# A change to a kernel

A Trainium2 kernel in raw Bass. Each change is traced through the code before it is run; then its result is given, and at the end why.

## The inputs

From the reference program:

~~~python
D_MODEL = 1024
BATCH = 1
SEQ = 512
DEPTH = 1
MEM_LEN = 256
SSM_WIDTH = 512
SSM_GROUP = 16
SSM_GROUPS = SSM_WIDTH // SSM_GROUP
SSM_STATE = 64
SSM_DT_MIN = 1e-3
SSM_DT_MAX = 1e-1
SSM_EIG_CLIP = -1e-4
N_HEADS = 16
N_KV_HEADS = 4
HEAD_DIM = 64
GQA_GROUP = N_HEADS // N_KV_HEADS
CMP_BLOCK = 32
CMP_STRIDE = 16
CMP_HIDDEN = 256
SLC_BLOCK = 64
SLC_TOP_N = 8
WINDOW = 512
Q_BLOCK = 64
SEL_BIG = 1e9
X_HEADS = 4
X_HEAD_DIM = D_MODEL // X_HEADS
D_FF = 256 * ((8 * D_MODEL + 3 * 256 - 1) // (3 * 256))
DEEPNORM_ALPHA = (2.0 * DEPTH) ** 0.25
DEEPNORM_BETA = (8.0 * DEPTH) ** -0.25
LN_EPS = 1e-5
Q_WIDTH = N_HEADS * HEAD_DIM
KV_WIDTH = 2 * N_KV_HEADS * HEAD_DIM
IN_SPLITS = (SSM_WIDTH, Q_WIDTH, KV_WIDTH, KV_WIDTH, KV_WIDTH, 3 * N_HEADS, 2 * D_MODEL)
IN_WIDTH = sum(IN_SPLITS)
kernel_name = "hybrid_s5_nsa_deepnorm_layer"
~~~

The reference program's inputs, by name, type and shape:

~~~text
x: float32 [1, 512, 1024]
mem: float32 [1, 256, 1024]
ln_emb_g: float32 [1024]
ln_emb_b: float32 [1024]
w_in: float32 [1, 1024, 5168]
ssm_a_re: float32 [1, 32, 64]
ssm_a_im: float32 [1, 32, 64]
ssm_b_re: float32 [1, 32, 64, 16]
ssm_b_im: float32 [1, 32, 64, 16]
ssm_c_re: float32 [1, 32, 16, 64]
ssm_c_im: float32 [1, 32, 16, 64]
ssm_d: float32 [1, 512]
ssm_log_dt: float32 [1, 32]
ssm_w_glu: float32 [1, 512, 512]
ssm_b_glu: float32 [1, 512]
ssm_w_out: float32 [1, 512, 1024]
cmp_pos: float32 [1, 2, 32, 64]
cmp_w1: float32 [1, 2, 2048, 256]
cmp_b1: float32 [1, 2, 256]
cmp_w2: float32 [1, 2, 256, 64]
nsa_w_out: float32 [1, 1024, 1024]
w_out: float32 [1, 1024, 1024]
ln1_g: float32 [1, 1024]
ln1_b: float32 [1, 1024]
xattn_w_q: float32 [1, 1024, 1024]
xattn_w_kv: float32 [1, 1024, 2048]
xattn_w_o: float32 [1, 1024, 1024]
ln2_g: float32 [1, 1024]
ln2_b: float32 [1, 1024]
ffn_w_in: float32 [1, 1024, 5632]
ffn_w_out: float32 [1, 2816, 1024]
ln3_g: float32 [1, 1024]
ln3_b: float32 [1, 1024]
~~~

## The kernel

This version passes the check below. Parts that the changes do not touch are left out, as marked.

~~~python
import math
from contextlib import ExitStack
import concourse.bass as bass
from concourse import mybir
ALU = mybir.AluOpType
ACT = mybir.ActivationFunctionType
AX = mybir.AxisListType
F32 = mybir.dt.float32
F32R = mybir.dt.float32r
P = 128
D = 1024
T = 512
KT = D // P
# ... lines 14 to 18 left out
NH, NKV, HD = 16, 4, 64
# ... lines 20 to 34 left out
STAGES = [("u", 4), ("kvc", 4), ("q", 8), ("k", 4), ("gmixa", 6), ("glu", 2), ("gmixb", 2), ("sso", 4), ("v", 4),
          ("gmixc", 8), ("nsa", 8), ("wx", 16),
          ("xv", 8), ("xq", 8), ("xo", 8), ("fin", 2 * KF), ("fout", KF)]
BLOCKS = {}
UNITS = 4 * NH * 2
SCORE_BANKS = (0, 1, 6)
XSCORE_BANKS, XTURN = (2, 3, 0, 1), 3
DELTA_BANK = (6, 5)
H0_BANKS, CT_BANKS = (2, 3, 4, 5, 0, 1, 6, 7), (1, 6)
TURN, PV = 8, 10
# ... lines 45 to 50 stand in the diff
_at = 0
for _n, _c in STAGES:
    BLOCKS[_n] = _at
    _at += _c
NBLOCKS = _at
FOUR_FROM = BLOCKS["wx"] + 2
def build(nc, I, out):
# ... lines 58 to 65 left out
    wlo = [at(f"wlo{r}", [P, 1024], r * 4 * KB, F32R) for r in range(4)]
# ... lines 67 to 69 left out
    hHi = at("hHi", [P, KT, T], 40 * KB, F32R)
    hLo = at("hLo", [P, KT, T], 56 * KB, F32R)
    G = at("G", [P, 2 * KT, T], RX)
# ... lines 73 to 136 left out
    gateT = G[:, 15, :]
    VA = at("VA", [P, 4, 512], RX + 32 * KB)
    Xc = at("Xc", [P, 2, NKV + 1, T], RX + 40 * KB)
# ... lines 140 to 142 left out
    hidK = at("hidK", [P, 2, NKV, 32], RX + 97 * KB)
    hidV = at("hidV", [P, 2, NKV, 4, 32], RX + 65 * KB)
    kS = at("kS", [P, 4, T], RG + 16 * KB)
    PTr = [at(f"PTr{i}", [P, T], RX + (40 + 2 * i) * KB) for i in range(4)]
    Tc = [at(f"Tc{i}", [P, NH, 32], RX + (52 + 2 * i) * KB) for i in range(2)]
    dist = at("dist", [P, T], RX + 56 * KB)
    Sr = [at(f"Sr{i}", [P, T], RX + (64 + 2 * i) * KB) for i in range(RING)]
    kcT = at("kcT", [P, NKV, 2, 32], RX + 84 * KB)
    Vbd = at("Vbd", [P, NKV, 4, HD], RX + 88 * KB)
    PTc = [at(f"PTc{i}", [P, NKV, P], RX + (94, 96, 48, 50)[i] * KB) for i in range(4)]
# ... lines 153 to 165 left out
    xoHi = at("xoHi", [P, KT, T], RX, F32R)
# ... lines 167 to 180 left out
    with ctx:
        def sem(name):
            return ctx.enter_context(nc.semaphore(name))
        bank = [ctx.enter_context(nc.psum_tensor(f"bank{i}", [P, 512], F32)) for i in range(8)]
        w_landed = [sem(f"w_landed{r}") for r in range(4)]
        w_hi_ready, w_lo_ready, w_used = sem("w_hi_ready"), sem("w_lo_ready"), sem("w_used")
        tile_act, tile_dve = sem("tile_act"), sem("tile_dve")
# ... lines 188 to 220 left out
        score_done, max_done, exp_done, turned, turned_dve, turned_act, pv_done = (
            sem("score_done"), sem("max_done"), sem("exp_done"), sem("turned"), sem("turned_dve"),
            sem("turned_act"), sem("pv_done"))
        cscore_done, tc_ready, pc_ready, csum_ready, cturned, ptc_ready, cpv_done = (
# ... lines 225 to 230 stand in the diff
            sem("sd_ready"), sem("nrm_ready"), sem("hf_ready"))
        mem_turned, memhi_ready, memlo_ready, xv_ready = (
            sem("mem_turned"), sem("memhi_ready"), sem("memlo_ready"), sem("xv_ready"))
        xs_done, xmax_ready, xexp_done, xp_ready, xt_done, xpt_ready, xo_done, xohi_ready, xolo_ready = (
# ... lines 235 to 252 left out
        TA = {"kvc": 2, "q": 6, "k": 14, "gmixa": 18, "gmixb": 24, "gmixc": 26}
        TA_END = 34
        TD = {"sso": 2, "nsa": 10, "wx": 18, "xq": 34, "xo": 42, "fout": 50}
        GM = {"gmixa": 0, "gmixb": 6, "gmixc": 8}
        def hi_of(c):
            return whi_late[c % 4] if c >= FOUR_FROM else whi[c % 2]
        def at_step(i, times, c):
            return c if i is None else i * times + c
        @block.sync
        def _(sp_):
            for a in range(4):
                sp_.dma_start(xtok[:, a, :], I["x"][0, a * P:(a + 1) * P, :]).then_inc(x_landed[a], 16)
            def load(c, i, dst, src):
                if i is not None or c >= 4:
                    sp_.wait_ge(w_used, at_step(i, 4, c - 3))
# ... lines 268 to 336 left out
            for z in range(2):
                for e in range(2):
                    src = kvcT[64 * e:64 * e + 64, 2 * z:2 * z + 2, :]
                    dst = Xc[:, z, e:NKV:2, :]
# ... lines 341 to 347 left out
            column_tiles("gmixc", w_in, C_GM + 8 * P, tiles=(0, 1))
            sp_.wait_ge(xc_landed, 8 * 16)
            sp_.wait_ge(tile_act, TA["k"] + 4)
            for e in range(2):
                sp_.dma_start(kS[64 * e:64 * e + 64, :, :], kT[64 - 64 * e:128 - 64 * e, :, :]).then_inc(ks_landed, 16)
            column_tiles("gmixc", w_in, C_GM + 8 * P, tiles=(2, 3, 4, 5, 6, 7))
# ... lines 354 to 364 left out
            for a in range(4):
                for half in range(2):
# ... lines 367 to 370 left out
                    c = slice(512 * half, 512 * half + 512)
# ... lines 372 to 374 left out
        def _(act):
# ... lines 376 to 384 left out
            def split(c, i=None):
                act.wait_ge(w_landed[c % 4], at_step(i, 32, c // 4 * 32 + 32))
                if i is not None or c >= 2:
                    act.wait_ge(w_used, at_step(i, 4, c - 3 if c >= FOUR_FROM + 2 else c - 1))
                act.activation(hi_of(c)[:, :], wraw[c % 4][:, :], ACT.Copy).then_inc(w_hi_ready, 1)
            def split_ahead(name):
                b0 = BLOCKS[name] + 3
                with act.Fori(0, dict(STAGES)[name] // 4) as i:
                    for j in range(4):
                        split(b0 + j, i)
# ... lines 395 to 402 left out
            def deviation(n):
                act.wait_ge(var_ready, n)
                act.activation(rstd[:, :], rstd[:, :], ACT.Sqrt).then_inc(sd_ready, 1)
            def o_hi(a, g):
                a.wait_ge(pv_done, 16 * (g + 1))
                a.activation(hHi[:, 4 * (g % 2):4 * (g % 2) + 4, (3 - g // 2) * P:(4 - g // 2) * P],
                             bank[4 + g % 2][:, :].rearrange("p (k n) -> p k n", k=4), ACT.Copy).then_inc(ohi_ready, 1)
            def xo_hi(a, h):
                for dt in range(2):
                    a.wait_ge(xo_done, 2 * h + dt + 1)
                    a.activation(xoHi[:, 2 * h + dt, :], bank[6 + dt][:, :], ACT.Copy).then_inc(xohi_ready, 1)
            def h_hi(a, n, m, col):
                a.wait_ge(nrm_ready, KT * (n - 1) + m + 1)
                a.activation(hHi[:, m, :], xc[:, m, :], ACT.Identity, scale=vecT[:, col + m:col + m + 1],
# ... lines 417 to 423 left out
            for pair in range(2):
                two = slice(2 * pair, 2 * pair + 2)
# ... lines 426 to 429 left out
                split(pair)
            for k in range(KT):
# ... lines 432 to 436 left out
                act.activation(hHi[:, k, :], hF[:, k, :], ACT.Copy).then_inc(hhi_ready, 1)
            split(2)
            act.wait_ge(er_ready, 1)
            act.activation(sp["er"][:, :], sp["er"][:, :], ACT.Exp).then_inc(mag_ready, 1)
            split(3)
# ... lines 442 to 444 left out
            for ri in range(2):
                act.wait_ge(ct_turned, ri + 1)
                for q in range(2):
                    last = act.activation(Ct[64 * q:64 * q + 64, ri, :, :], bank[CT_BANKS[ri]][:, :].rearrange(
                        "p (g q c) -> p q g c", q=2, c=GC)[64 * q:64 * q + 64, q], ACT.Copy)
                last.then_inc(ct_ready, 1)
            for c in range(4, 6):
                split(c)
            act.wait_ge(w_used, BLOCKS["u"] + 4)
            for r in range(4):
                act.activation(U1[:, :, r, :], bank[2 + r][:, :].rearrange("p (g c) -> p g c", g=NG), ACT.Copy).then_inc(
                    u1_ready, 1)
            def key_tile(name, t, row, scale=None):
                c = BLOCKS[name] + t
                split(c + 2)
                act.wait_ge(w_used, c + 1)
                if scale is None:
                    act.activation(kqT[:, row + t, :], bank[t % 2][:, :], ACT.Copy).then_inc(tile_act, 1)
                else:
                    act.activation(kqT[:, row + t, :], bank[t % 2][:, :], ACT.Identity, scale=scale).then_inc(tile_act, 1)
            def gate_tile(name, t):
                c = BLOCKS[name] + t
                split(c + 2)
                act.wait_ge(w_used, c + 1)
                act.activation(G[:, GM[name] + t, :], bank[t % 2][:, :], ACT.Sigmoid).then_inc(tile_act, 1)
            for t in range(4):
                key_tile("kvc", t, 8)
            for j in range(4):
                act.wait_ge(ut_turned, j + 1)
                act.activation(UT[:, 8 * j:8 * j + 8, :], bank[2 + j][:, :].rearrange("p (g n) -> p g n", g=8),
                               ACT.Copy).then_inc(ut_ready, 1)
            for t in range(2):
                key_tile("q", t, 0, qscale[:, t:t + 1])
            for j in range(8):
                act.wait_ge(wst_turned, j + 1)
                act.activation(Wst[:, j // 4, 4 * (j % 4):4 * (j % 4) + 4, :], bank[2 + j % 4][:, :].rearrange(
                    "p (g n) -> p g n", g=4), ACT.Copy).then_inc(wst_ready, 1)
            for j in range(4):
                act.wait_ge(s_done, j + 1)
                act.activation(H[:, j // 2, 8 * (j % 2):8 * (j % 2) + 8, 1:NCH + 1], bank[2 + j][:, :].rearrange(
                    "p (g n) -> p g n", g=8), ACT.Copy).then_inc(h_loaded, 1)
# ... lines 486 to 497 left out
            for ct in range(4):
                act.wait_ge(gelu_done, ct + 1)
                act.activation(gHi[:, ct, :], gF[:, ct, :], ACT.Copy).then_inc(ghi_ready, 1)
            for t in range(4, 6):
                gate_tile("gmixa", t)
            split(BLOCKS["glu"] + 2)
            split(BLOCKS["glu"] + 3)
            act.wait_ge(vec_ready, 1)
            act.wait_ge(w_used, BLOCKS["glu"] + 2)
            for m in range(4):
                act.activation(yF[:, m, :], bank[2 + m][:, :], ACT.Sigmoid, bias=vecT[:, 64 + m:65 + m]).then_inc(glu_sig, 1)
            act.dma_start(w1[:, :, :, :], I["cmp_w1"][0].rearrange("z (r p) e -> p z r e", p=P)).then_inc(w1_landed, 16)
            for m in range(4):
                act.wait_ge(yf_ready, m + 1)
                act.activation(yHi[:, m, :], yF[:, m, :], ACT.Copy).then_inc(yhi_ready, 1)
            for t in range(2):
                gate_tile("gmixb", t)
            for b in range(4):
                split(BLOCKS["sso"] + b + 2)
            for b in range(4):
                split(BLOCKS["v"] + b + 2)
            act.wait_ge(gate_done, 1)
            for e in range(2):
                rows_e, tok = slice(64 * e, 64 * e + 3 * NH), slice(256 * e, 256 * e + 256)
                act.activation(gateT[rows_e, tok], bank[6][rows_e, tok], ACT.Sigmoid).then_inc(gate_sig, 1)
            for j in range(4):
                act.wait_ge(hidb_ready, j + 1)
                src = bank[2 + j][:, 0:NKV * NCMP].rearrange("p (h n) -> p h n", h=NKV)
                if j < 2:
                    dst = hidK[:, j, :, 0:NCMP]
                else:
                    dst, src = hidV[:, j - 2, :, :, 0:NCMP], src[:, :, None, :].to_broadcast([P, NKV, 4, NCMP])
                act.activation(dst, src, ACT.Gelu_apprx_tanh, bias=hidb[:, j:j + 1]).then_inc(hid_ready, 1)
            gate_tile("gmixc", 0)
            gate_tile("gmixc", 1)
            def compressed_exp(qi):
# ... lines 534 to 545 stand in the diff
                if u < UNITS:
                    m, br, e, qi = unit(u)
                    n, h = P * (qi + 1), 2 * m + e
# ... lines 549 to 554 stand in the diff
                    act.wait_ge(turned, v + 1)
                    if v >= 4:
                        act.wait_ge(pv_done, v - 3)
                    act.activation(PTr[v % 4][:, 0:n], bank[TURN_BANKS[v % 3]][:, 0:n], ACT.Copy).then_inc(turned_act, 1)
                if u % 16 == O_STEP and u > 16:
# ... lines 560 to 562 left out
            for stage in ("nsa", "wx"):
                if stage == "wx":
                    for j in range(4):
                        act.wait_ge(mem_turned, j + 1)
                        act.activation(memHi[:, 2 * j:2 * j + 2, :], bank[2 + j][:, :].rearrange(
                            "p (k n) -> p k n", k=2), ACT.Copy).then_inc(memhi_ready, 1)
                    for j in range(3):
                        split(BLOCKS["wx"] + 1 + j)
                    for j in range(15):
                        for m in {9: (0, 1, 2, 3), 11: (4, 5), 13: (6,)}.get(j, ()):
                            square(1, m)
                        split(BLOCKS["wx"] + 4 + j)
                    square(1, 7)
                else:
# ... lines 577 to 582 stand in the diff
            b0 = BLOCKS["xv"]
            split(b0 + 3)
            delta_square(1)
            deviation(1)
            split(b0 + 4)
            for m in range(KT):
                h_hi(act, 1, m, 16)
                if m < 4:
                    split(b0 + 5 + m)
                elif m == 5:
                    split(b0 + 9)
            split(b0 + 10)
# ... lines 595 to 605 left out
            for t in range(8):
                for m in {5: (0, 1, 2, 3), 6: (4, 5), 7: (6,)}.get(t, ()):
                    square(2, m)
                split(BLOCKS["xo"] + t + 3)
# ... lines 610 to 617 left out
            def gate_split(i, t):
                split(b0 + 2 * t + 3, i)
            def hidden_hi(i, t, which):
                act.wait_ge(sf_ready, i * 2 + (t + 3))
                act.activation(sHi[:, i * 2 + t, :], sF[which][:, :], ACT.Copy).then_inc(shi_ready, 1)
            def silu(i, t):
                split(b0 + 2 * t + 4, i)
                act.wait_ge(w_used, at_step(i, 4, b0 + 2 * t + 1))
# ... lines 626 to 638 left out
            for c in range(BLOCKS["fout"] + 3, NBLOCKS):
                split(c)
            def scale_row(a):
                act.wait_ge(rstd3_ready, a + 1)
                for half in range(1 if a < 2 else 2):
                    c = slice(512 * half, 512 * half + 512)
# ... lines 645 to 652 left out
        def _(pool):
# ... lines 654 to 666 left out
            def lo(c, i=None):
                pool.wait_ge(w_hi_ready, at_step(i, 4, c + 1))
                pool.tensor_tensor(wlo[c % 4][:, :], wraw[c % 4][:, :], hi_of(c)[:, :].bitcast(F32),
                                   ALU.subtract).then_inc(w_lo_ready, 1)
# ... lines 671 to 676 left out
            def h_lo(m, count):
# ... lines 678 to 680 left out
                pool.tensor_tensor(hLo[:, m, :], hF[:, m, :], hHi[:, m, :].bitcast(F32), ALU.subtract).then_inc(
# ... lines 682 to 694 left out
            lo_range(4, BLOCKS["gmixc"] + 2)
# ... lines 696 to 699 left out
            lo_range(BLOCKS["gmixc"] + 2, BLOCKS["nsa"] + 1)
# ... lines 701 to 716 left out
            for i, (a, half) in enumerate(SHIFTED_BY_POOL):
                c = slice(512 * half, 512 * half + 512)
# ... lines 719 to 721 left out
        def _(dve):
# ... lines 723 to 729 left out
            dve.memset(nmax[:, :], 0.0).then_inc(tile_act, 2)
            dve.memset(cmax[:, :], 0.0).then_inc(tile_dve, 2)
            dve.memset(xmax[:, :], 0.0).then_inc(sf_ready, 2)
            for h in range(NH):
                half, m = slice(64 * (h % 2), 64 * (h % 2) + 64), h // 2
# ... lines 735 to 744 left out
            def pair_variance(pair):
# ... lines 746 to 748 left out
                two = slice(2 * pair, 2 * pair + 2)
                dve.tensor_scalar(rinv[:, two], bnmv[:, two, 1], EPS, None, ALU.add).then_inc(var0_ready, 1)
            def pair_low(pair):
                two = slice(2 * pair, 2 * pair + 2)
# ... lines 753 to 835 left out
            for q in range(2):
                rows_q = slice(64 * q, 64 * q + 64)
# ... lines 838 to 888 left out
            for gp in range(0, NGP, 8):
                half = slice(gp, gp + 8)
# ... lines 891 to 913 left out
            dve.wait_ge(tile_act, TA["gmixb"] + 2)
            for t in range(KT):
                if t % 2:
                    dve.wait_ge(w_used, BLOCKS["sso"] + t // 2 + 1)
                else:
                    dve.wait_ge(sso_tile, t // 2 + 1)
                gv = G[:, t, :].rearrange("p (c j) -> p j c", j=CH)
                tt(gv, gv, bank[t % 2][:, :].rearrange("p (j c) -> p j c", j=CH), ALU.mult).then_inc(tile_dve, 1)
            dve.wait_ge(tile_dve, TD["sso"] + 8)
            for z in range(2):
                last = dve.memset(Xc[:, z, NKV, :], 0.0)
            link(last)
            dve.tensor_copy(Xc[:, :, NKV, 0:32:2], posT[:, :, :]).then_inc(pos_ready, 1)
            dve.wait_ge(w_used, BLOCKS["v"] + 4)
# ... lines 928 to 930 left out
            for j in range(4):
                dve.wait_ge(hid_done, j + 1)
                tt(hidb[:, j:j + 1], bank[2 + j][:, NKV * NCMP:NKV * NCMP + 1], vecT[:, 68 + j:69 + j], ALU.add).then_inc(
# ... lines 934 to 943 left out
            for e in range(2):
                last = dve.tensor_copy(kcT[64 * e:64 * e + 64, :, e, :], bank[6][64 * e:64 * e + 64, 0:P].rearrange(
                    "p (h n) -> p h n", h=NKV))
            last.then_inc(kc_ready, 1)
            dve.wait_ge(vc_done, 1)
            for g in range(4):
                last = dve.tensor_copy(Vbd[32 * g:32 * g + 32, :, g, :], bank[7][32 * g:32 * g + 32, 0:256].rearrange(
                    "p (h d) -> p h d", h=NKV))
            last.then_inc(vc_ready, 1)
            dve.wait_ge(dist_ready, 1)
            def o_lo(g):
                dve.wait_ge(ohi_ready, g + 1)
                dst = slice(4 * (g % 2), 4 * (g % 2) + 4), slice((3 - g // 2) * P, (4 - g // 2) * P)
                tt(hLo[:, dst[0], dst[1]], bank[4 + g % 2][:, :].rearrange("p (k n) -> p k n", k=4),
                   hHi[:, dst[0], dst[1]].bitcast(F32), ALU.subtract).then_inc(olo_ready, 1)
            def compressed_scores(qi):
# ... lines 960 to 962 left out
                t = Tc[qi % 2]
# ... lines 964 to 968 left out
                tt(t[:, :, :], t[:, :, :], slope_row[:, :, None].to_broadcast([P, NH, 32]), ALU.mult).then_inc(tc_ready, 1)
            def compressed_sums(qi):
                dve.wait_ge(pc_ready, qi + 1)
                t = Tc[qi % 2]
                link(dve.tensor_reduce(wcmp[:, :], t[:, :, :], AX.X, ALU.add))
                link(dve.tensor_scalar(wcmp[:, :], wcmp[:, :], 1e-30, None, ALU.max))
                link(dve.reciprocal(wcmp[:, :], wcmp[:, :]))
                if qi == 0:
                    dve.wait_ge(gate_ready, 1)
                link(tt(wcmp[:, :], wcmp[:, :], gates[:, 3 - qi, 0:3 * NH:3], ALU.mult))
# ... lines 979 to 985 stand in the diff
            compressed_scores(1)
            compressed_copy(0)
            compressed_sums(1)
            compressed_copy(1)
            compressed_scores(2)
# ... lines 991 to 998 stand in the diff
                    n, h = P * (qi + 1), 2 * m + e
                    dve.wait_ge(score_done, u + 1)
                    if u >= RING:
                        dve.wait_ge(turned, u - RING + 1)
# ... lines 1003 to 1013 left out
                v = u - TURN
                if 0 <= v < UNITS and v % 2 == 0:
                    n = P * (unit(v)[3] + 1)
                    dve.wait_ge(turned, v + 1)
# ... lines 1018 to 1027 stand in the diff
                    tt(mF[s][:, :], bank[s][:, :], G[:, i * 2 + (s + KT), :], ALU.mult).then_inc(tile_dve, 1)
                    dve.wait_ge(tile_dve, i * 2 + (TD["nsa"] + s + 1))
                    tt(mF[s][:, :], mF[s][:, :], G[:, i * 2 + s, :], ALU.add).then_inc(mf_ready, 1)
                    dve.wait_ge(mhi_ready, i * 2 + (s + 1))
                    tt(mLo[:, i * 2 + s, :], mF[s][:, :], mHi[:, i * 2 + s, :].bitcast(F32), ALU.subtract).then_inc(
# ... lines 1033 to 1037 left out
            def residual(n, t, c, after):
                dve.wait_ge(w_used, c + 1)
# ... lines 1040 to 1067 left out
            def normalize(n, between):
# ... lines 1069 to 1076 left out
                dve.wait_ge(sd_ready, n)
# ... lines 1078 to 1084 left out
            def stream_lo(m):
                dve.wait_ge(hf_ready, m + 1)
                dve.wait_ge(hhi_ready, KT + m + 1)
                tt(hLo[:, m, :], hF[:, m, :], hHi[:, m, :].bitcast(F32), ALU.subtract).then_inc(hlo_ready, 1)
            b0 = BLOCKS["wx"]
            for t in range(KT):
                residual(1, t, b0 + 2 * t, TD["wx"] + 2 * t + 1)
                dve.wait_ge(w_used, b0 + 2 * t + 2)
# ... lines 1093 to 1096 left out
            dve.wait_ge(w_used, BLOCKS["xv"] + 8)
# ... lines 1098 to 1102 left out
            with dve.Fori(0, 4) as i:
                for s in range(2):
                    dve.wait_ge(w_used, i * 2 + (b0 + s + 1))
                    dve.tensor_scalar(qx[:, i * 2 + s, :], bank[s][:, :], (D // XH) ** -0.5, None, ALU.mult).then_inc(
                        tile_dve, 1)
            def xo_lo(h):
                for dt in range(2):
                    dve.wait_ge(xohi_ready, 2 * h + dt + 1)
                    tt(xoLo[:, 2 * h + dt, :], bank[6 + dt][:, :], xoHi[:, 2 * h + dt, :].bitcast(F32),
# ... lines 1112 to 1140 left out
            with dve.Fori(0, KF // 2) as i:
                for t in range(2):
                    dve.wait_ge(w_used, i * 4 + (b0 + 2 * t + 2))
# ... lines 1144 to 1149 left out
            for a in range(4):
# ... lines 1151 to 1156 left out
                for half in range(2):
                    c = slice(512 * half, 512 * half + 512)
# ... lines 1159 to 1164 left out
                for half in (0, 1):
                    if (a, half) in SHIFTED_BY_DVE:
                        c = slice(512 * half, 512 * half + 512)
# ... lines 1168 to 1170 left out
        def _(pe):
            def mm(o, w, a, start, stop):
                return pe.matmul(o, w, a, start=start, stop=stop)
            def mm3(o, w_hi, w_lo, a_hi, a_lo, start, stop):
                mm(o, w_hi, a_hi, start, False)
                mm(o, w_hi, a_lo, False, False)
                return mm(o, w_lo, a_hi, False, stop)
            def dense_tile(c, bk, a_hi, a_lo, i=None, n=T, made=None):
                pe.wait_ge(w_lo_ready, at_step(i, 4, c + 1))
                for k in range(KT):
                    if made:
                        pe.wait_ge(*made(k))
                    w = slice(P * k, P * k + P)
                    last = mm3(bank[bk][:, 0:n], hi_of(c)[:, w], wlo[c % 4][:, w], a_hi[:, k, :], a_lo[:, k, :],
                               k == 0, k == KT - 1)
                last.then_inc(w_used, 1)
            def tile_stage(name, a_hi, a_lo, freed, base, n=T, made=None, after={}):
                b0, count = BLOCKS[name], dict(STAGES)[name]
                def tile(i, t):
                    pe.wait_ge(freed, at_step(i, 4, base + t - 1))
                    dense_tile(b0 + t, t % 2, a_hi, a_lo, i, n, made if t == 0 else None)
# ... lines 1192 to 1200 left out
            def front_tile(name, t):
                pe.wait_ge(tile_act, TA[name] + t - 1)
                dense_tile(BLOCKS[name] + t, t % 2, hHi, hLo)
# ... lines 1204 to 1223 left out
            def parameters():
                pe.wait_ge(hf0_ready, 5)
                pe.wait_ge(rep_ready, 1)
                mm(bank[0][:, 64:64 + NG], rep16[:, :, :].rearrange("p j c -> p (j c)"), dT[:, :], True, True)
# ... lines 1228 to 1241 left out
            for b in range(4):
                hi, lo = whi[(BLOCKS["u"] + b) % 2], wlo[(BLOCKS["u"] + b) % 4]
                pe.wait_ge(w_lo_ready, BLOCKS["u"] + b + 1)
                for kk in range(2):
                    k = 2 * b + kk
                    w = slice(512 * kk, 512 * kk + 512)
                    pe.wait_ge(hhi_ready, k + 1)
                    for r in range(4):
                        if k == 0:
                            pe.wait_ge(hf0_ready, r + 1)
                        mm(bank[2 + r][:, :], hHi[:, k, r:T:4], hi[:, w], k == 0, False)
                        mm(bank[2 + r][:, :], hHi[:, k, r:T:4], lo[:, w], False, False)
                    pe.wait_ge(hlo_ready, k + 1)
                    for r in range(4):
                        last = mm(bank[2 + r][:, :], hLo[:, k, r:T:4], hi[:, w], False, k == KT - 1)
                last.then_inc(w_used, 1)
                if b == 0:
                    parameters()
                elif b == 1:
# ... lines 1261 to 1263 left out
            for t in range(4):
                front_tile("kvc", t)
# ... lines 1266 to 1272 left out
            for t in range(2):
                front_tile("q", t)
# ... lines 1275 to 1284 left out
            def last_step(g0):
                for gp in range(g0, g0 + 4):
                    for ri in range(2):
                        last = mm(bank[6][:, 2 * GC * gp:2 * GC * gp + 2 * GC], Pw[:, ri, gp].rearrange("p j c -> p (j c)"),
# ... lines 1289 to 1292 left out
            for j in range(4):
                for gp in range(8 * (j % 2), 8 * (j % 2) + 8):
                    for q in range(2):
                        last = mm(bank[2 + j][64 * q:64 * q + 64, NCH * (gp % 8):NCH * (gp % 8) + NCH],
                                  Wst[:, j // 2, gp, 64 * q:64 * q + 64], UT[:, 2 * gp + q, :], True, True)
                last.then_inc(s_done, 1)
            for t in range(2, 8):
                front_tile("q", t)
# ... lines 1301 to 1304 left out
            for t in range(4):
                front_tile("k", t)
            for t in range(3):
                front_tile("gmixa", t)
# ... lines 1309 to 1311 left out
            for q in range(4):
# ... lines 1313 to 1316 left out
                for gp in range(4 * q, 4 * q + 4):
                    for e in range(2):
                        mm(y_out(gp, e), UT[:, 2 * gp + e, :], Mst[:, :, 2 * gp + e, :], gp % 4 == 0, False)
                for gp in range(4 * q, 4 * q + 4):
                    for ri in range(2):
                        for e in range(2):
                            half = slice(64 * e, 64 * e + 64)
                            last = mm(y_out(gp, e), H[half, ri, gp, 0:NCH], Ost[half, ri, gp].rearrange("p j c -> p (j c)"),
                                      False, ri == 1 and gp % 4 == 3)
                last.then_inc(y_done, 1)
            front_tile("gmixa", 3)
# ... lines 1328 to 1333 left out
            for t in range(4, 6):
                front_tile("gmixa", t)
            pe.wait_ge(glo_ready, 4)
            for b in range(2):
                hi, lo = whi[(BLOCKS["glu"] + b) % 2], wlo[(BLOCKS["glu"] + b) % 4]
                pe.wait_ge(w_lo_ready, BLOCKS["glu"] + b + 1)
                for kk in range(2):
                    for m in range(4):
                        w = slice(512 * kk + P * m, 512 * kk + P * m + P)
                        k = 2 * b + kk
                        last = mm3(bank[2 + m][:, :], hi[:, w], lo[:, w], gHi[:, k, :], gLo[:, k, :],
                                   k == 0, k == 3)
                last.then_inc(w_used, 1)
            for t in range(2):
                front_tile("gmixb", t)
            pe.wait_ge(ylo_ready, 4)
            for t in range(KT):
                b = BLOCKS["sso"] + t // 2
                hi, lo = whi[b % 2], wlo[b % 4]
                pe.wait_ge(w_lo_ready, b + 1)
                if t >= 2:
                    pe.wait_ge(tile_dve, TD["sso"] + t - 1)
                else:
                    pe.wait_ge(tile_act, TA["gmixb"] + t + 1)
                for k in range(4):
                    w = slice(256 * k + P * (t % 2), 256 * k + P * (t % 2) + P)
                    last = mm3(bank[t % 2][:, :], hi[:, w], lo[:, w], yHi[:, k, :], yLo[:, k, :], k == 0, k == 3)
                last.then_inc(w_used if t % 2 else sso_tile, 1)
            for b in range(4):
                hi, lo = whi[(BLOCKS["v"] + b) % 2], wlo[(BLOCKS["v"] + b) % 4]
                pe.wait_ge(w_lo_ready, BLOCKS["v"] + b + 1)
                for kk in range(2):
                    k = 2 * b + kk
                    w = slice(512 * kk, 512 * kk + 512)
                    for a in range(4):
                        tok = slice(P * a, P * a + P)
                        last = mm3(bank[2 + a][:, :], hHi[:, k, tok], hLo[:, k, tok], hi[:, w], lo[:, w],
                                   k == 0, k == KT - 1)
                last.then_inc(w_used, 1)
            pe.wait_ge(wg_landed, 16)
            for k in range(KT):
                for e in range(2):
                    tok = slice(256 * e, 256 * e + 256)
                    last = mm(bank[6][64 * e:64 * e + 3 * NH, tok], wg[:, k, :], hF[:, k, tok], k == 0, k == KT - 1)
# ... lines 1378 to 1382 left out
            for j in range(4):
                for r in range(16):
                    last = mm(bank[2 + j][:, 0:(NKV + 1) * NCMP], w1[:, j // 2, r, P * (j % 2):P * (j % 2) + P],
# ... lines 1386 to 1388 left out
            for a in range(4):
                rows_e = slice(64 * (a // 2), 64 * (a // 2) + 3 * NH)
# ... lines 1391 to 1394 left out
            front_tile("gmixc", 0)
# ... lines 1396 to 1399 left out
            for kk in range(2):
                last = mm(bank[6][:, 0:P], w2[:, 0, kk, :], hidK[:, kk, :, :], kk == 0, kk == 1)
            last.then_inc(kc_done, 1)
            for h in range(NKV):
                for kk in range(2):
                    last = mm(bank[7][:, HD * h:HD * h + HD], hidV[:, kk, h, :, :].rearrange("p g n -> p (g n)"),
                              w2[:, 1, kk, 0:HD], kk == 0, kk == 1)
            last.then_inc(vc_done, 1)
            front_tile("gmixc", 1)
            def compressed_scores(qi):
                if qi >= 2:
                    pe.wait_ge(ptc_ready, qi - 1)
                for m in range(8):
                    last = mm(bank[6 + qi % 2][:, 64 * m:64 * m + 64], qT[:, m, P * (3 - qi):P * (3 - qi) + P],
                              kcT[:, m // 2, :, :], True, True)
                last.then_inc(cscore_done, 1)
# ... lines 1416 to 1422 stand in the diff
            pe.wait_ge(vc_ready, 1)
            compressed_scores(0)
            front_tile("gmixc", 2)
            compressed_scores(1)
            front_tile("gmixc", 3)
            compressed_turn(0)
            front_tile("gmixc", 4)
            compressed_turn(1)
# ... lines 1431 to 1458 stand in the diff
                        last = pe.transpose(bank[TURN_BANKS[v % 3]][:, P * kt:P * kt + P], Sr[v % RING][:, P * kt:P * kt + P],
                                            ident[:, :])
                    last.then_inc(turned, 1)
                w = u - PV
                if 0 <= w < UNITS and w % 2 == 1:
# ... lines 1464 to 1469 stand in the diff
                        pe.wait_ge(olo_ready, w // 16 - 1)
                    if br == 0:
                        for e in range(2):
                            mm(bank[4 + w // 16 % 2][64 * e:64 * e + 64, c:c + P], Vbd[:, m // 2, (2 * m + e) % 4, :],
                               PTc[w // 32][:, m // 2, :], True, False)
                    for kt in range(qi + 1):
                        for e in range(2):
                            last = mm(bank[4 + w // 16 % 2][64 * e:64 * e + 64, c:c + P], VA[:, kt, vcol:vcol + HD],
                                      PTr[(w - 1 + e) % 4][:, P * kt:P * kt + P], False, br == 1 and kt == qi)
                    last.then_inc(pv_done, 2)
            tile_stage("nsa", hHi, hLo, tile_dve, TD["nsa"], made=lambda k: (olo_ready, 7 + k // 4))
# ... lines 1481 to 1484 left out
                        c = 256 * kk + P * a
                        last = pe.transpose(bank[2 + j][:, c:c + P], memF[:, a, P * (2 * j + kk):P * (2 * j + kk) + P],
                                            ident[:, :])
                last.then_inc(mem_turned, 1)
            def shift(n):
# ... lines 1490 to 1495 stand in the diff
                mm(bank[7][:, :], mean_w[:, :], ssum[:, :], True, False)
                if n == 1:
                    pe.wait_ge(sq_ready, 7)
                    mm(bank[7][:, :], mean_w[:, :], sq[2][:, :], False, False)
                    pe.wait_ge(delta_sum, 3)
                    mm(delta, mean_w[:, :], hsum[:, :], True, True).then_inc(delta_ready, 1)
                else:
                    pe.wait_ge(delta_sum, 5)
                    mm(delta, mean_w[:, :], hsum[:, :], True, False)
                    pe.wait_ge(xc_ready, 2 * KT)
                    mm(delta, mean_w[:, :], xc[:, 7, :], False, True).then_inc(delta_ready, 1)
                pe.wait_ge(sq_ready, KT * n)
                mm(bank[7][:, :], mean_w[:, :], sq[3][:, :], False, True).then_inc(var_done, 1)
            b0 = BLOCKS["wx"]
            for t in range(KT):
                pe.wait_ge(tile_dve, TD["wx"] + (2 * t - 3 if t >= 2 else t - 1))
                dense_tile(b0 + 2 * t, t % 2, mHi, mLo, made=(lambda k: (mlo_ready, k + 1)) if t == 0 else None)
# ... lines 1513 to 1518 left out
                dense_tile(b0 + 2 * t + 1, 2 + t % 2, memHi, memLo, n=MEM)
            pe.wait_ge(tile_dve, TD["xq"])
            for k in range(KT):
                hi, lo = hi_of(BLOCKS["xv"] + k), wlo[(BLOCKS["xv"] + k) % 4]
                pe.wait_ge(w_lo_ready, BLOCKS["xv"] + k + 1)
                for a in range(2):
                    tok = slice(P * a, P * a + P)
                    for half in range(2):
                        w = slice(512 * half, 512 * half + 512)
                        last = mm3(bank[2 + 2 * a + half][:, :], memHi[:, k, tok], memLo[:, k, tok], hi[:, w],
                                   lo[:, w], k == 0, k == KT - 1)
                last.then_inc(w_used, 1)
                if k == 0:
                    variance(1)
            tile_stage("xq", hHi, hLo, tile_dve, TD["xq"], made=lambda k: (hlo_ready, KT + k + 1))
            pe.wait_ge(xv_ready, 1)
            NX = 4 * XH
            def xo_rows(t, ks):
                c = BLOCKS["xo"] + t
                pe.wait_ge(w_lo_ready, c + 1)
                for k in ks:
                    pe.wait_ge(xolo_ready, k + 1)
                    w = slice(P * k, P * k + P)
                    last = mm3(bank[t % 2][:, :], hi_of(c)[:, w], wlo[c % 4][:, w], xoHi[:, k, :], xoLo[:, k, :],
                               k == 0, k == KT - 1)
                if k == KT - 1:
                    last.then_inc(w_used, 1)
# ... lines 1546 to 1552 left out
            def values(h):
# ... lines 1554 to 1557 left out
                for dt in range(2):
                    for kt in range(2):
                        c0 = 256 * h + P * dt
                        last = mm(bank[6 + dt][:, :], vx[:, kt, c0:c0 + P], xPT[h % 2][:, kt, :], kt == 0, kt == 1)
                    last.then_inc(xo_done, 1)
            for n in range(NX):
# ... lines 1564 to 1568 left out
                for kk in range(2):
                    last = mm(bank[XSCORE_BANKS[n % 4]][:, 0:MEM], qx[:, 2 * h + kk, P * qi:P * qi + P], kxT[:, 2 * h + kk, :],
# ... lines 1571 to 1586 left out
            xo_rows(0, (6, 7))
            xo_rows(1, (6, 7))
            for t in range(2, KT):
                pe.wait_ge(tile_dve, TD["xo"] + t - 1)
                dense_tile(BLOCKS["xo"] + t, t % 2, xoHi, xoLo)
# ... lines 1592 to 1597 stand in the diff
                for s in range(2):
                    c = b0 + 2 * t + s
                    pe.wait_ge(w_lo_ready, i * 4 + (c + 1))
                    for k in range(KT):
                        w = slice(P * k, P * k + P)
                        last = mm3(bank[2 * t + s][:, :], hi_of(c)[:, w], wlo[c % 4][:, w], hHi[:, k, :], hLo[:, k, :],
                                   k == 0, k == KT - 1)
                    last.then_inc(w_used, 1)
            for k in range(KT):
                w = slice(P * k, P * k + P)
                pe.wait_ge(hhi_ready, 2 * KT + k + 1)
                for s in range(3):
                    pe.wait_ge(w_lo_ready, b0 + s + 1)
                    mm(bank[s][:, :], hi_of(b0 + s)[:, w], hHi[:, k, :], k == 0, False)
                    mm(bank[s][:, :], wlo[(b0 + s) % 4][:, w], hHi[:, k, :], False, False)
            for s in range(3):
                for k in range(KT):
                    pe.wait_ge(hlo_ready, 2 * KT + k + 1)
                    last = mm(bank[s][:, :], hi_of(b0 + s)[:, P * k:P * k + P], hLo[:, k, :], False, k == KT - 1)
                last.then_inc(w_used, 1)
            dense_tile(b0 + 3, 3, hHi, hLo)
# ... lines 1619 to 1623 left out
            for a in (2, 3, 0, 1):
                if a == 0:
                    pe.wait_ge(sf_ready, KF + 2)
                for half in range(2):
                    for m in range(4):
                        mm(bank[2 * a + half][:, P * m:P * m + P], hF[:, 4 * half + m, P * a:P * a + P], alpha_w[:, :],
# ... lines 1630 to 1632 left out
            def down(k, a, half, stop=False):
                c = b0 + k
                tok, w = slice(P * a, P * a + P), slice(512 * half, 512 * half + 512)
                return mm3(bank[2 * a + half][:, :], sHi[:, k, tok], sLo[:, k, tok], hi_of(c)[:, w], wlo[c % 4][:, w],
                           False, stop)
            for k in range(KF - 3):
                pe.wait_ge(w_lo_ready, b0 + k + 1)
# ... lines 1640 to 1642 left out
                last.then_inc(w_used, 1)
            pe.wait_ge(w_lo_ready, NBLOCKS - 1)
            for a in range(3):
# ... lines 1646 to 1648 left out
                if a == 0:
                    pe.wait_ge(w_lo_ready, NBLOCKS)
# ... lines 1651 to 1674 left out
~~~

## The check

Each version is built for the chip and then run in the instruction-level simulator with its race detector on. The run must end, and the outputs must be finite and agree with the reference within bounds. A version can fail by a data race, a semaphore race, a deadlock, NaN or inf, wrong values, a read of memory that it has not written, or a refusal by the build. The simulator fills memory that was never written with NaN and refuses most reads of bytes that still belong to an earlier tile.

## Change 1, to the kernel above

~~~diff
--- before.py
+++ after.py
@@ -45,6 +45,7 @@
 RING = 10
 O_STEP = 11
 TURN_BANKS = (2, 3, 7)
+CTURN_BANKS = (6, 7, 6, 5)
 SHIFTED_BY_POOL, SHIFTED_BY_DVE = [(0, 0), (1, 0), (2, 0), (2, 1)], [(0, 1), (1, 1), (3, 0), (3, 1)]
 def unit(u):
     return 4 * (u // 16 % 2) + u % 16 // 4, u // 2 % 2, u % 2, 3 - u // 32
@@ -225,6 +226,7 @@
             sem("cscore_done"), sem("tc_ready"), sem("pc_ready"), sem("csum_ready"), sem("cturned"),
             sem("ptc_ready"), sem("cpv_done"))
         ohi_ready, olo_ready = sem("ohi_ready"), sem("olo_ready")
+        raw_ready, late_sig = sem("raw_ready"), sem("late_sig")
         mf_ready, mhi_ready, mlo_ready = sem("mf_ready"), sem("mhi_ready"), sem("mlo_ready")
         xc_ready, sq_ready, var_done, var_ready, sd_ready, nrm_ready, hf_ready = (
             sem("xc_ready"), sem("sq_ready"), sem("var_done"), sem("var_ready"),
@@ -534,12 +536,17 @@
                 act.wait_ge(tc_ready, qi + 1)
                 act.activation(Tc[qi % 2][:, :, :], Tc[qi % 2][:, :, :], ACT.Exp).then_inc(pc_ready, 1)
             compressed_exp(0)
-            for t in range(2, 8):
+            def raw_tile(t):
+                act.wait_ge(w_used, BLOCKS["gmixc"] + t + 1)
+                act.activation(G[:, GM["gmixc"] + t, :], bank[t - 2][:, :], ACT.Copy).then_inc(raw_ready, 1)
+            for t in range(2, 7):
                 c = BLOCKS["gmixc"] + t
-                if t < 7:
-                    split(c + 2)
-                act.wait_ge(w_used, c + 1)
-                act.activation(G[:, GM["gmixc"] + t, :], bank[t % 2][:, :], ACT.Sigmoid).then_inc(tile_act, 1)
+                split(c + 2)
+                if t == 6:
+                    raw_tile(t)
+                else:
+                    act.wait_ge(w_used, c + 1)
+                    act.activation(G[:, GM["gmixc"] + t, :], bank[t % 2][:, :], ACT.Sigmoid).then_inc(tile_act, 1)
                 if t in (3, 5, 6):
                     compressed_exp({3: 1, 5: 2, 6: 3}[t])
             for u in range(UNITS + PV):
@@ -549,6 +556,8 @@
                     act.wait_ge(max_done, u + 1)
                     act.activation(Sr[u % RING][:, 0:n], Sr[u % RING][:, 0:n], ACT.Exp, bias=nmax[:, u % 8:u % 8 + 1],
                                    scale=-1.0, accum_out=sums[:, qi % 2, 1 + br, h:h + 1]).then_inc(exp_done, 1)
+                if u == 8:
+                    raw_tile(7)
                 v = u - TURN
                 if 0 <= v < UNITS and v % 2 == 1:
                     n = P * (unit(v)[3] + 1)
@@ -577,6 +586,9 @@
                     for t in range(KT + 1):
                         if t < KT:
                             split(BLOCKS["nsa"] + t + 1)
+                        if t == 0:
+                            act.wait_ge(raw_ready, 2)
+                            act.activation(G[:, 14:16, :], G[:, 14:16, :], ACT.Sigmoid).then_inc(late_sig, 1)
                         if t >= 1:
                             act.wait_ge(mf_ready, t)
                             act.activation(mHi[:, t - 1, :], mF[(t - 1) % 2][:, :], ACT.Copy).then_inc(mhi_ready, 1)
@@ -979,7 +991,7 @@
                 tt(t[:, :, :], t[:, :, :], wcmp[:, :, None].to_broadcast([P, NH, 32]), ALU.mult).then_inc(csum_ready, 1)
             def compressed_copy(qi):
                 dve.wait_ge(cturned, qi + 1)
-                dve.tensor_copy(PTc[qi][:, :, :], bank[6 + qi % 2][:, :].rearrange("p (h n) -> p h n", h=NKV)).then_inc(
+                dve.tensor_copy(PTc[qi][:, :, :], bank[CTURN_BANKS[qi]][:, :].rearrange("p (h n) -> p h n", h=NKV)).then_inc(
                     ptc_ready, 1)
             compressed_scores(0)
             compressed_sums(0)
@@ -991,8 +1003,6 @@
             compressed_sums(2)
             compressed_scores(3)
             compressed_copy(2)
-            compressed_sums(3)
-            compressed_copy(3)
             for u in range(UNITS + PV):
                 if u < UNITS:
                     m, br, e, qi = unit(u)
@@ -1018,10 +1028,15 @@
                     if v >= 4:
                         dve.wait_ge(pv_done, v - 3)
                     dve.tensor_copy(PTr[v % 4][:, 0:n], bank[TURN_BANKS[v % 3]][:, 0:n]).then_inc(turned_dve, 1)
+                if u == 12:
+                    compressed_sums(3)
+                elif u == 18:
+                    compressed_copy(3)
                 if u % 16 == O_STEP and u > 16:
                     o_lo(u // 16 - 1)
             o_lo(7)
             b0 = BLOCKS["nsa"]
+            dve.wait_ge(late_sig, 1)
             with dve.Fori(0, 4) as i:
                 for s in range(2):
                     dve.wait_ge(w_used, i * 2 + (b0 + s + 1))
@@ -1416,7 +1431,7 @@
             def compressed_turn(qi):
                 pe.wait_ge(csum_ready, qi + 1)
                 for kv in range(NKV):
-                    last = pe.transpose(bank[6 + qi % 2][:, P * kv:P * kv + P], Tc[qi % 2][:, 4 * kv:4 * kv + 4, :].rearrange(
+                    last = pe.transpose(bank[CTURN_BANKS[qi]][:, P * kv:P * kv + P], Tc[qi % 2][:, 4 * kv:4 * kv + 4, :].rearrange(
                         "p h n -> p (h n)"), ident[:, :])
                 last.then_inc(cturned, 1)
             pe.wait_ge(kc_ready, 1)
@@ -1431,28 +1446,41 @@
             compressed_scores(2)
             front_tile("gmixc", 5)
             compressed_scores(3)
-            front_tile("gmixc", 6)
+            dense_tile(BLOCKS["gmixc"] + 6, 4, hHi, hLo)
             compressed_turn(2)
-            front_tile("gmixc", 7)
-            compressed_turn(3)
-            pe.wait_ge(tile_act, TA_END)
+            def last_tile_rows(ks):
+                c = BLOCKS["gmixc"] + 7
+                pe.wait_ge(w_lo_ready, c + 1)
+                for k in ks:
+                    w = slice(P * k, P * k + P)
+                    last = mm3(bank[5][:, :], hi_of(c)[:, w], wlo[c % 4][:, w], hHi[:, k, :], hLo[:, k, :],
+                               k == 0, k == KT - 1)
+                if k == KT - 1:
+                    last.then_inc(w_used, 1)
+            pe.wait_ge(tile_act, TA_END - 2)
             pe.wait_ge(ks_landed, 32)
-            pe.wait_ge(ptc_ready, 3)
             for u in range(UNITS + PV):
                 for v in (u, u + 1) if u < UNITS and u % 2 == 0 else ():
                     m, br, e, qi = unit(v)
+                    if v == 2:
+                        pe.wait_ge(ptc_ready, 3)
                     if v >= 3:
                         pe.wait_ge(max_done, v - 2)
                     half, kv = slice(64 * e, 64 * e + 64), m // 2
                     keys = kT if kv % 2 == e else kS
                     mm(bank[SCORE_BANKS[v % 3]][:, 0:P * (qi + 1)], qT[half, m, P * qi:P * qi + P],
                        keys[half, 2 * br + kv // 2, 0:P * (qi + 1)], True, True).then_inc(score_done, 1)
+                if u in (0, 2, 4, 6):
+                    last_tile_rows((u, u + 1))
+                elif u == 16:
+                    pe.wait_ge(raw_ready, 2)
+                    compressed_turn(3)
                 v = u - TURN
                 if 0 <= v < UNITS:
                     qi = unit(v)[3]
                     pe.wait_ge(scaled, v + 1)
                     if v == 2:
-                        pe.wait_ge(ptc_ready, 4)
+                        pe.wait_ge(tc_ready, 4)
                     elif v >= 3:
                         pe.wait_ge(turned_dve if v % 2 else turned_act, (v - 3) // 2 + 1)
                     for kt in range(qi + 1):
@@ -1464,6 +1492,10 @@
                     m, br, _, qi = unit(w)
                     pe.wait_ge(turned_dve, w // 2 + 1)
                     pe.wait_ge(turned_act, w // 2 + 1)
+                    if w == 1:
+                        pe.wait_ge(raw_ready, 1)
+                    elif w == 17:
+                        pe.wait_ge(ptc_ready, 4)
                     c, vcol = P * (m % 4), 256 * br + HD * (m // 2)
                     if w % 16 == 1 and w > 32:
                         pe.wait_ge(ohi_ready, w // 16 - 1)
@@ -1490,6 +1522,9 @@
                 pe.wait_ge(pool_const, 1)
                 pe.wait_ge(half_ready, 3 * n)
                 mm(bank[6][:, :], mean_w[:, :], hsum[:, :], True, True).then_inc(shift_ready, 1)
+            def keep_clock(bk, hi, times):
+                for _ in range(times):
+                    mm(bank[bk][:, :], hi[:, 0:P], hi, True, True)
             def variance(n):
                 delta = bank[DELTA_BANK[n - 1]][:, :]
                 pe.wait_ge(ssum_ready, 5 if n == 1 else 11)
@@ -1592,6 +1627,9 @@
                 if t == 4:
                     shift(2)
             variance(2)
+            keep_clock(3, xoHi[:, 0, :], 8)
+            pe.wait_ge(sd_ready, 2)
+            keep_clock(3, xoHi[:, 0, :], 18)
             b0 = BLOCKS["fin"]
             def gate_up(i, t):
                 pe.wait_ge(sf_ready, i * 2 + (t + 1))
~~~

### Trace

1. Hunks in order.
 - `CTURN_BANKS = (6, 7, 6, 5)`: the transpose bank for each compressed block; qi 3 moves from bank 7 to bank 5.
 - New semaphores `raw_ready`, `late_sig`.
 - ACT: gmixc tiles 2..5 keep the sigmoid. Tile 6 is copied raw from bank 4 to G[14], and tile 7 raw from bank 5 to G[15] at u == 8.
 - ACT, nsa stage t == 0: in-place sigmoid of G[14:16], then `late_sig`.
 - DVE: `compressed_copy` uses the table; `compressed_sums(3)` moves to u == 12 and `compressed_copy(3)` to u == 18; a `late_sig` wait precedes the nsa loop.
 - PE: tile 6 into bank 4; tile 7 split over u = 0, 2, 4, 6 into bank 5; `compressed_turn(3)` at u == 16; waits moved.
 - PE: `keep_clock`, 8 + 18 matmuls into bank 3, around a `sd_ready` wait.

2. tile_act count. `TA["gmixc"]` is 26, and six sigmoid tiles (0..5) now end at 32. PE waits `TA_END - 2` = 32, and scores v = 0, 1 then overwrite banks 0, 1, last read for tiles 4 and 5. `front_tile("gmixc", 5)` needs 30, reached at tile 3. No other printed wait asks for 33 or 34.

3. Bank 4 for tile 6. `dense_tile(BLOCKS["gmixc"] + 6, 4, hHi, hLo)` carries no bank wait. The earlier reader is the Gelu of j = 2, signalled by `hid_ready`. The PE wait before the kc matmuls is in an omitted line, yet kc and vc read hidK and hidV, and tile 6 comes after `kc_ready`, `vc_ready` and `csum_ready`. DVE's `vc_ready` copy depends on `vc_done`, which depends on the hidV values. The order therefore rests on a data dependency that the passing code must already satisfy. Next use of bank 4: PV w = 1 at u = 11, after `pe.wait_ge(raw_ready, 1)`, and ACT's first raw copy is tile 6. Closed.

4. Bank 5. Rows (0,1), (2,3), (4,5), (6,7) accumulate with start at k = 0 and stop at k = 7. Does a score's start flag between them destroy the partial sum? The Trainium skill's PSUM page says a first matmul clears bits only in its own bank; scores go to 0, 1, 6, so the partial survives. PE u = 6 increments `w_used` to gmixc + 8. ACT u = 8 waits exactly that and copies bank 5 (`bank[t - 2]`, t = 7). PE u = 16 waits `raw_ready` 2 and then transposes into bank 5. DVE u = 18 waits `cturned` 4 and copies. PV first uses bank 5 at w = 17 (u = 27), behind `ptc_ready` 4. Every handover is signalled.

5. Banks 6 and 7. v = 2 is the first score in bank 6; it waits `ptc_ready` 3, which is copy(2), the last reader there. The first transpose in bank 7 is v = 2 at u = 10. Its last earlier user is compressed scores(3), read by DVE before `tc_ready` 4. That increment sits on a multiply that consumes the block derived from the bank; the intermediate lines are omitted, but the multiply needs their result. `pe.wait_ge(tc_ready, 4)` covers it. Copy(1), also in bank 7, was covered by `ptc_ready` 2 before scores(3).

6. Does the split tile deadlock?
 - ACT pre-loop, t = 6: `split(c + 2)` needs w_used gmixc + 7, which is tile 6, issued before `compressed_turn(2)`. exp(3) needs tc_ready 4; DVE scores(3) follows sums(2), which needs exp(2) from t = 5. PE scores(3) precedes tile 6. No cycle.
 - PE u = 0 needs `w_lo_ready` gmixc + 8: ACT split that block at t = 5.
 - ACT u = 8 waits max_done 9, so PE must reach u = 8; its tile rows are finished at u = 6 and `raw_ready` 2 is first needed at u = 16.
 - DVE u = 12 waits pc_ready 4, given by ACT before its loop.
 - PE u = 16 needs csum_ready 4; its scores 16 and 17 need max_done 15, DVE u = 14, already later than the sums.
 - DVE u = 18: v = 10 needs turned 11 (PE u = 18) and pv_done 7 (w = 7, PE u = 17, raised to 8). PE u = 17 needs turned_dve 4 (DVE u = 14) and turned_act 4 (ACT u = 15). cturned 4 came at PE u = 16.
 - PE u = 27 waits ptc_ready 4 from DVE u = 18, which needs nothing later from PE. Closed.

7. Lifetime of Tc[1], which now lives until PE u = 16. Tc[1] is RX + 54..56 KB. In the loop, PTr holds 40..48, PTc[2..3] 48..52, dist 56..58, Sr 64..84, kcT 84..85, Vbd from 88, PTc[0..1] 94..98. None overlaps. Omitted buffer lines cannot be judged. PTc[3] is written at u = 18 and first read at w // 32 = 3, so w = 97. wcmp has visible users only in `compressed_sums`.

8. Gates. G[15] is also `gateT`: does the raw copy destroy gate inputs? The gate transposes precede `front_tile("gmixc", 0)` on PE and tile 7's `w_used` follows, so they are over. The sigmoid `G[:, 14:16, :]` waits `raw_ready` 2, giving completion, not merely issue. DVE reads G[14], G[15] as `i * 2 + (s + KT)` at i = 3, after `late_sig` 1. ACT issues it after split(nsa + 1), which needs w_used nsa = tile 7; it waits on nothing from DVE's nsa loop. The value is Sigmoid of an fp32 copy, the same as before.

9. Weight slots. nsa 0 reuses the hi slot of tile 6 (c % 2), released by its w_used. Tile 7's slot is reused by nsa 1, whose split needs w_used nsa, after the loop's u = 6. Prefetch only waits on the same monotone PE count.

10. `keep_clock(3, xoHi[:, 0, :], 8)`: operands [P,128] and [P,512], both F32R, 512 columns into one bank. Bank 3 was an XSCORE bank (n = 13 last); PE later wrote banks 0 and 1 in the xo stage and waited `xolo_ready` up to 8, which depends on every head's probabilities, so bank 3's readers are past. xo tiles use banks 0, 1; shift uses 6; variance(2) uses 7 and 5. Next, `dense_tile(b0 + 3, 3, ...)` restarts bank 3 on the same engine. The dummy result has no reader.

11. Does something overwrite xoHi before the 18 late reads? xc and sq are written while xo tiles still read xoHi, so they should lie elsewhere; hHi and hLo are at 40..72 KB. Printed hidden-layer writes follow PE's fin `w_used`, hence follow these reads. Loads in omitted lines that might claim RX after xo cannot be seen. `sd_ready` 2: ACT's Sqrt of norm 2 needs var_ready, from `var_done`, which PE issued in `variance(2)` just before. No cycle.

12. Weighing. No printed line leaves a bank, slot or count unordered. The riskiest access is the transpose of block 3 into bank 5, closed by `pe.wait_ge(raw_ready, 2)` before it and `ptc_ready` 4 at w = 17. Residual doubt is an omitted writer over xoHi, or an omitted wait on the old `tile_act` total. The forecast is a pass.

Verdict before the run: it passes the check (chance of passing: 80 in 100).

### Result

The version passed the check.

## Why change 1 passed

A near version deadlocked:

~~~text
DeadlockException: Deadlock detected!
simulate(): machine quiescent with 77 timeline(s) still parked — deadlock:
  core 0 I-1210: parked on SemWait { wait: SyncWait { sync_type: semaphore, id: 192, ant_name: Some("max_done"), wait_mode: sem_ge_imm, wait_value: Some(1), wait_reg: None }, receive_overhead_ns: 8 }
[cut]
~~~

From that version to this one (the hunks that bear on the fault; 10 others are left out):

~~~diff
--- before.py
+++ after.py
@@ -992,6 +1004,4 @@
             compressed_scores(3)
             compressed_copy(2)
-            compressed_sums(3)
-            compressed_copy(3)
             for u in range(UNITS + PV):
                 if u < UNITS:
@@ -1019,8 +1029,13 @@
                         dve.wait_ge(pv_done, v - 3)
                     dve.tensor_copy(PTr[v % 4][:, 0:n], bank[TURN_BANKS[v % 3]][:, 0:n]).then_inc(turned_dve, 1)
+                if u == 12:
+                    compressed_sums(3)
+                elif u == 18:
+                    compressed_copy(3)
                 if u % 16 == O_STEP and u > 16:
                     o_lo(u // 16 - 1)
             o_lo(7)
             b0 = BLOCKS["nsa"]
+            dve.wait_ge(late_sig, 1)
             with dve.Fori(0, 4) as i:
                 for s in range(2):
@@ -1447,5 +1471,8 @@
                     mm(bank[SCORE_BANKS[v % 3]][:, 0:P * (qi + 1)], qT[half, m, P * qi:P * qi + P],
                        keys[half, 2 * br + kv // 2, 0:P * (qi + 1)], True, True).then_inc(score_done, 1)
-                if u == 2:
+                if u in (0, 2, 4, 6):
+                    last_tile_rows((u, u + 1))
+                elif u == 16:
+                    pe.wait_ge(raw_ready, 2)
                     compressed_turn(3)
                 v = u - TURN
~~~

The change moves block 3's transpose into the PE unit loop, so its DVE reader must not block that loop. PE v = 3 waits `max_done` 1, an increment that DVE makes inside its own unit loop.

In the near version PE ran `compressed_turn(3)` under `if u == 2:`, after scores 2 and 3 of that trip. DVE still ran `compressed_sums(3)` and `compressed_copy(3)` ahead of `for u in range(UNITS + PV):`. The copy waits `cturned` 4, which only `compressed_turn(3)` supplies. PE could not pass v = 3 and DVE could not start its first unit, each waiting for the other. The message's parked wait on `max_done` with value 1 fits that PE wait, and equally ACT's `act.wait_ge(max_done, u + 1)` at u = 0; either one shows that DVE had not finished its first unit. The DVE side is likely in the cut part.

Here `elif u == 18:` places the copy after the transpose at PE u = 16. To reach u = 16, PE's latest score wait is `max_done` 15, from DVE u = 14. The sums run at DVE u = 12 and supply `csum_ready` 4. PE next needs `ptc_ready` 4 only at w = 17, u = 27. Bank 5 is handed over by `raw_ready` 2. The rule comes from the code: an in-order stream must not wait for an event whose producer first needs that stream's later work.

The trace in hindsight. The forecast was right. Step 6 decided it: its counts recompute, namely `max_done` 15 for scores 16 and 17, `turned` 11 at PE u = 18, `pv_done` 7 met by w = 7, and `ptc_ready` 4 at u = 27. It closed the cycle that the near version met without naming the old placement as the danger.

Step 3 rested on an omitted wait before the kc matmuls, steps 7 and 11 on omitted buffer addresses, step 5 on omitted lines of `compressed_scores`. The pass settles those doubts for the simulator: no other reader needed the old `tile_act` total, and nothing conflicted with the late xoHi reads. It settles nothing about the chip.

To carry over. When a producer block moves into a software-pipelined loop on one engine, move its consumer on the other engine as well if it stands ahead of work that a wait the producer passes first needs, and check that every such wait is met by trips that precede the consumer.
